# A change to a kernel

A Trainium2 kernel in raw Bass. Each change is traced through the code before it is run; then its result is given, and at the end why.

## The inputs

From the reference program:

~~~python
D_MODEL = 1024
BATCH = 1
SEQ = 256
DEPTH = 2
CONV_CH = 512
CONV_WIDTH = 31
RET_HEADS = 4
RET_DK = 128
RET_DV = 256
RET_CHUNK = 128
RET_ROPE_BASE = 10000.0
NSA_HEADS = 8
NSA_GROUPS = 2
NSA_HPG = NSA_HEADS // NSA_GROUPS
NSA_DH = 64
NSA_N_BRANCH = 3
CMP_BLOCK = 32
CMP_STRIDE = 16
CMP_HIDDEN = 256
SEL_BLOCK = 64
SEL_TOPK = 16
SEL_QBLOCK = 64
WINDOW = 512
WIN_QBLOCK = 128
ROPE_THETA = 500000.0
ROT_DIM = NSA_DH // 4
N_EXPERTS = 64
N_EXPERT_GROUPS = 8
TOPK_GROUPS = 4
TOPK = 8
D_EXPERT = 256
D_SHARED = 256
ROUTED_SCALE = 2.5
MOE_TOKEN_BLOCK = 128
N_BRANCHES = 3
DN_ALPHA = (2.0 * DEPTH) ** 0.25
DN_BETA = (8.0 * DEPTH) ** -0.25
LN_EPS = 1e-5
NEG = -1e30
D_IN = sum(IN_WIDTHS)
kernel_name = "hybrid_conv_retnet_nsa_moe_deepnorm"
~~~

The reference program's inputs, by name, type and shape:

~~~text
x: float32 [1, 256, 1024]
positions: int32 [1, 256]
w_in: float32 [2, 1024, 8472]
conv_dw: float32 [2, 31, 512]
conv_db: float32 [2, 512]
conv_ln_g: float32 [2, 512]
conv_ln_b: float32 [2, 512]
conv_w_pw: float32 [2, 512, 1024]
ret_w_o: float32 [2, 1024, 1024]
nsa_pe_k: float32 [2, 32, 64]
nsa_w1_k: float32 [2, 2048, 256]
nsa_w2_k: float32 [2, 256, 64]
nsa_pe_v: float32 [2, 32, 64]
nsa_w1_v: float32 [2, 2048, 256]
nsa_w2_v: float32 [2, 256, 64]
nsa_w_o: float32 [2, 512, 1024]
w_out: float32 [2, 1024, 1024]
ln1_g: float32 [2, 1024]
ln1_b: float32 [2, 1024]
router_w: float32 [2, 1024, 64]
router_b: float32 [2, 64]
moe_w1: float32 [2, 64, 1024, 256]
moe_w3: float32 [2, 64, 1024, 256]
moe_w2: float32 [2, 64, 256, 1024]
shared_w1: float32 [2, 1024, 256]
shared_w3: float32 [2, 1024, 256]
shared_w2: float32 [2, 256, 1024]
ln2_g: float32 [2, 1024]
ln2_b: float32 [2, 1024]
~~~

## The kernel

This version passes the check below. Parts that the changes do not touch are left out, as marked.

~~~python
from contextlib import ExitStack
import numpy as np
import concourse.bass as bass
from concourse import mybir
F32 = mybir.dt.float32
I32 = mybir.dt.int32
F32R = mybir.dt.float32r
ALU = mybir.AluOpType
ACT = mybir.ActivationFunctionType
AX = mybir.AxisListType
P = 128
L = 2
T = 256
TT = T // P
D = 1024
KD = D // P
CH = 512
KC = CH // P
TAPS = 31
RH, RDK, RDV = 4, 128, 256
NH, NG, DH = 8, 2, 64
HPG = NH // NG
CB, CS = 32, 16
NCMP = (T - CB) // CS + 1
CHID = 256
ROT = DH // 4
NE, NEG_, TOPG, TOPK = 64, 8, 4, 8
FE = 256
SCALE_ROUTED = 2.5
ALPHA = (2.0 * L) ** 0.25
EPS = 1e-5
NEG = -1e30
BANK = 512
WIDTHS = (CH, CH, RH * RDK, RH * RDK, RH * RDV, RH * RDV, NH * DH) + (NG * DH,) * 6 + (NH * 3, 3 * D)
(Z_CA, Z_CB, Z_RQ, Z_RK, Z_RV, Z_RG, Z_NQ, Z_KC, Z_VC, Z_KS, Z_VS, Z_KW, Z_VW, Z_NG, Z_MG, D_IN) = \
    [sum(WIDTHS[:i]) for i in range(len(WIDTHS) + 1)]
FULL_BLOCKS = D_IN // BANK
LAST_COLS = D_IN - FULL_BLOCKS * BANK
ITEMS = ["in"] * (FULL_BLOCKS + 1) + ["conv_pw", "ret_o0", "ret_o1", "w1_k", "w1_v",
                                      "nsa_o", "out0", "out1"]
RING = 2
SLOT = KD * BANK
EXPERT = 3 * KD * FE
E_SLOTS = 4
CAP = 64
PAIRS = NE // 2
ROUNDS = T // CAP
MAX_MORE = T * TOPK // CAP
E_ALL = NE + 1
Z0 = RING * SLOT
ARENA = max(Z0 + TT * D_IN, E_SLOTS * EXPERT)
CHAN_ROWS = TAPS + 3
RF = RDK // 2
NF = ROT // 2
FR = RF + NF
CONSTS = {"ident": P, "decay": RH * T, "mask": 2 * P, "cmp_add": TT * NCMP, "cmp_01": TT * NCMP, "freq": FR,
          "before": P, "ones": P, "count": T + CAP}
def shape_constants():
# ... lines 59 to 73 left out
    out["freq"] = np.tile(np.concatenate([ret, nsa])[None], (P, 1))
    out["before"] = (p[:, None] < p[None, :])
    out["ones"] = np.ones((P, P))
    out["count"] = np.tile(np.arange(1, T + CAP + 1)[None], (P, 1))
    return np.concatenate([out[k].reshape(P, n).astype(f) for k, n in CONSTS.items()], 1)
class Counts:
    def __init__(self, engine):
        self.engine = engine
        self.at = {}
    def done(self, ins, sem):
        ins.then_inc(sem, 1)
        self.at[sem.name] = self.at.get(sem.name, 0) + 1
        self.engine.wait_ge(sem, self.at[sem.name])
def build(nc, a, out):
    with ExitStack() as ctx:
        def sb(name, shape, dt=F32):
            return ctx.enter_context(nc.sbuf_tensor(name, shape, dt))
        def sem(name):
            return ctx.enter_context(nc.semaphore(name))
        consts = sb("consts", [P, sum(CONSTS.values())])
        c_at = dict(zip(CONSTS, np.cumsum([0] + list(CONSTS.values())).tolist()))
        def const(name):
            return consts[:, c_at[name]:c_at[name] + CONSTS[name]]
        ident = const("ident")
# ... lines 98 to 106 left out
        yT = sb("yT", [P, KD, T])
# ... lines 108 to 114 left out
        blocks_kv = shared_buf[:, 0:CB * NG * NCMP].rearrange("p (v c g n) -> p v c g n", v=2, c=CB // 2, g=NG)
        u_pad = shared_buf[:, 0:KC * (TAPS - 1 + T)].rearrange("p (k t) -> p k t", k=KC)
        E = sb("E", [P, 2, 4 * T])
        conv_acc = E[:, 0, :].rearrange("p (k t) -> p k t", k=KC)
        PT = sb("PT", [P, 4 * T])
        ret_p = PT[:, 0:2 * 3 * P].rearrange("p (b c) -> p b c", b=2)
        chan = sb("chan", [P, KC, CHAN_ROWS])
        chan_raw = E[0:CHAN_ROWS, 1, 0:CH]
        pe_raw = E[0:CB, 1, CH:CH + 2 * DH].rearrange("p (v d) -> p v d", v=2)
        peT = sb("peT", [DH, 2, CB])
        w2_kv = sb("w2_kv", [P, 2, 2, DH])
        hidT = sb("hidT", [P, 2, 2, NG * NCMP])
        hid = PT[0:NG * NCMP, 0:2 * CHID]
        k_cmp = sb("k_cmp", [NG * NCMP, DH])
        k_cmpT = sb("k_cmpT", [DH, NG * NCMP])
        v_cmp = sb("v_cmp", [NCMP, NG, DH])
        pcT = yT[0:NCMP, :, :].rearrange("p k t -> p (k t)").rearrange("p (t h q) -> p t h q", t=TT, h=NH)
        Ec = sb("Ec", [P, TT, NH, NCMP])
        pos_i = sb("pos_i", [P, TT + 1], I32)
        pos = sb("pos", [P, TT + 1])
        cos = sb("cos", [P, TT + 1, FR])
        sin = sb("sin", [P, TT + 1, FR])
# ... lines 137 to 155 left out
        product = yT[:, 0:2, :].rearrange("p k t -> p (k t)")
        hidden = qkT[:, 0, :, :]
        hiddenT = qkT[:, 1, :, :]
        ps = ctx.enter_context(nc.psum_tensor("ps", [P, 8, BANK], F32))
        def banks(b, n):
            return ps[:, b:b + n, :].rearrange("p b n -> p (b n)")
        pick = E[:, 1, 0:512].rearrange("p (b t a s) -> p b t a s", b=2, t=TT, a=2)
# ... lines 163 to 183 left out
        def lsem(name):
            layer_sems.append(sem(name))
            return layer_sems[-1]
        ring_loaded = [lsem(f"ring_loaded{s}") for s in range(RING)]
        item_done = lsem("item_done")
        chan_loaded, pe_loaded, w2_loaded = lsem("chan_loaded"), lsem("pe_loaded"), lsem("w2_loaded")
        norm_loaded, router_loaded = lsem("norm_loaded"), lsem("router_loaded")
        dve_step, act_step, pool_step = lsem("dve_step"), lsem("act_step"), lsem("pool_step")
# ... lines 192 to 204 left out
        y_taken = lsem("y_taken")
        ret_roped, nsa_roped = lsem("ret_roped"), lsem("nsa_roped")
        qk_turned, qk_ready = lsem("qk_turned"), lsem("qk_ready")
        ret_scores, ret_masked, ret_o, ret_o_copied = \
            lsem("ret_scores"), lsem("ret_masked"), lsem("ret_o"), lsem("ret_o_copied")
        ret_gated, ret_turned, yT_act, yT_dve = \
            lsem("ret_gated"), lsem("ret_turned"), lsem("yT_act"), lsem("yT_dve")
        nq_turned, nq_ready, nk_turned, nk_act, nk_dve = \
            lsem("nq_turned"), lsem("nq_ready"), lsem("nk_turned"), lsem("nk_act"), lsem("nk_dve")
        blocks_ready, hid_ready, hid_turned = lsem("blocks_ready"), lsem("hid_ready"), lsem("hid_turned")
        kv_cmp_done, kv_cmp_ready, k_cmp_turned, k_cmp_ready = \
            lsem("kv_cmp_done"), lsem("kv_cmp_ready"), lsem("k_cmp_turned"), lsem("k_cmp_ready")
        cmp_scores, cmp_shifted, cmp_exp, cmp_p, cmp_turned, cmp_pT, cmp_o = \
            [lsem(f"cmp_{n}") for n in ("scores", "shifted", "exp", "p", "turned", "pT", "o")]
        at_scores, at_masked, at_max, at_exp, at_turned, at_pT, at_o, at_o_taken = \
            [lsem(f"at_{n}") for n in ("scores", "masked", "max", "exp", "turned", "pT", "o", "o_taken")]
        nsa_ready, nsa_turned, nsa_oT = lsem("nsa_ready"), lsem("nsa_turned"), lsem("nsa_oT")
        m_ready, m_turned, mT_act, mT_dve = lsem("m_ready"), lsem("m_turned"), lsem("mT_act"), lsem("mT_dve")
        x1_ready, x1_turned, x1T_act, x1T_dve = \
            lsem("x1_ready"), lsem("x1_turned"), lsem("x1T_act"), lsem("x1T_dve")
        out_done = lsem("out_done")
        router_done, score_ready = lsem("router_done"), lsem("score_ready")
        up_loaded = [lsem(f"up_loaded{s}") for s in range(E_SLOTS)]
        down_loaded = [lsem(f"down_loaded{s}") for s in range(E_SLOTS)]
        up_done = lsem("up_done")
        silu_done = lsem("silu_done")
# ... lines 231 to 252 left out
        at = {name: n for n, name in enumerate(ITEMS)}
        def ring_slot(item):
            return ring[:, item % RING, :]
        w_up = [arena[:, s * 2 * KD * FE:(s + 1) * 2 * KD * FE].rearrange("p (w k f) -> p w k f", w=2, k=KD)
# ... lines 257 to 259 left out
        m_buf = z[:, :, 0:D]
        ret_out = z[:, :, Z_RQ:Z_RQ + RH * RDV]
        nsa_out = z[:, :, Z_NQ:Z_NQ + NH * DH]
        def up_loads(p, m, b):
            return 16 * p + 8 * (1 + b - slot_of(m, b)) + 32
        def down_loads(p, m, b):
            return 8 * p + 4 * (1 + b - slot_of(m, b)) + 16
        def slot_of(m, b):
            return (1 + 2 * m + b) % E_SLOTS
        def pipeline(eng, step):
            def peeled(p):
                step(p, p % 4, lambda d: 0 <= p + d < PAIRS)
            for p in range(2):
                peeled(p)
            with eng.Fori(0, (PAIRS - 4) // 4) as i:
                for j in range(4):
                    step(4 * i + (2 + j), (2 + j) % 4, lambda d: True)
            for p in range(PAIRS - 2, PAIRS + 1):
                peeled(p)
        def further_rounds(eng, step):
            wanted = eng.value_load(listed[0:1, 0:1], min_val=0, max_val=MAX_MORE)
            with eng.Fori(0, MAX_MORE // 8) as a:
                with eng.If(wanted > a * 8):
                    with eng.Fori(0, 2) as i:
                        for m in range(2):
                            with eng.If(wanted > a * 8 + i * 4 + 2 * m):
                                step(a * 4 + i * 2 + (PAIRS + m), m)
        def round_expert(eng, p, b):
            return eng.value_load(listed[0:1, bass.ds(2 * p + (1 + b - 2 * PAIRS), 1)], min_val=0, max_val=NE - 1)
        def round_start(eng, p, b):
            return eng.value_load(listed[0:1, bass.ds(2 * p + (1 + b - 2 * PAIRS + MAX_MORE), 1)], min_val=CAP, max_val=T)
        UNITS = [(br, tt, g) for br in range(2) for tt in range(TT) for g in range(NG)]
        def layer_end(eng, l):
            eng.sem_inc(engine_at_end, 1)
            eng.wait_ge(layer_open, l + 2)
            eng.sem_inc(layer_entered, 1)
        block = ctx.enter_context(nc.Block())
        @block.sync
        def _(sp):
# ... lines 299 to 301 left out
            with sp.Fori(0, L) as l:
# ... lines 303 to 312 left out
                with sp.Fori(0, (FULL_BLOCKS - 2) // 2) as i:
                    for j in range(2):
                        sp.wait_ge(item_done, 2 * i + j + 1)
                        sp.sem_inc(wait_passed, 1)
                        sp.dma_start(ring_slot(j).rearrange("p (k n) -> p k n", k=KD),
# ... lines 318 to 336 left out
                for n in range(FULL_BLOCKS, len(ITEMS)):
# ... lines 338 to 340 left out
                    sp.dma_start(ring_slot(n)[0:parts, 0:k * cols].rearrange("p (k n) -> p k n", k=k), src) \
                        .then_inc(ring_loaded[n % RING], 16)
                def load_up(v, s, w1=None, w3=None):
                    for i, w in enumerate((w1, w3) if w1 is not None else (moe_w1[l, v - 1], moe_w3[l, v - 1])):
                        sp.dma_start(w_up[s][:, i, :, :], w).then_inc(up_loaded[s], 16)
                def load_down(v, s, w2=None):
                    sp.dma_start(w_down[s], w2 if w2 is not None else moe_w2[l, v - 1]).then_inc(down_loaded[s], 16)
                def load_ahead(p, m):
                    sp.wait_ge(pair_up, p + 1)
                    sp.sem_inc(wait_passed, 1)
                    for b in range(2):
                        load_up(2 * p + (5 + b), (2 * m + 5 + b) % E_SLOTS)
                    sp.wait_ge(pair_used, p + 1)
                    sp.sem_inc(wait_passed, 1)
                    for b in range(2):
                        load_down(2 * p + (3 + b), (2 * m + 3 + b) % E_SLOTS)
# ... lines 357 to 374 left out
                def load_more(p, m):
                    sp.wait_ge(pair_up, p - 1)
                    sp.sem_inc(wait_passed, 1)
                    experts = [round_expert(sp, p, b) for b in range(2)]
                    for b in range(2):
                        load_up(None, slot_of(m, b), moe_w1[l, experts[b]], moe_w3[l, experts[b]])
                    sp.wait_ge(pair_used, p)
                    sp.sem_inc(wait_passed, 1)
                    for b in range(2):
                        load_down(None, slot_of(m, b), moe_w2[l, experts[b]])
# ... lines 385 to 404 left out
        def _(pe):
            def turn_model(src, banks_at, ready=None):
                for t in range(TT):
                    if ready:
                        ready(t)
                    for k in range(KD):
                        last = pe.transpose(ps[:, banks_at + k // 2, (k % 2 * TT + t) * P:(k % 2 * TT + t + 1) * P],
                                            src[:, t, k::KD], ident)
                return last
            def item_ready(n):
                pe.wait_ge(ring_loaded[n % RING], 16 * (n // RING + 1))
            def project(n, pair):
                cols = BANK if n != FULL_BLOCKS else LAST_COLS
                w = ring_slot(n)[:, 0:KD * cols].rearrange("p (k n) -> p k n", k=KD)
                for t in range(TT):
                    for k in range(KD):
                        last = pe.matmul(ps[:, 2 * pair + t, 0:cols], xT[:, k, t * P:(t + 1) * P], w[:, k, :],
                                         start=(k == 0), stop=(k == KD - 1))
                last.then_inc(item_done, 1)
            def full_output(act, k_chunks, half, n, tile_done=None):
                item_ready(n)
                w = ring_slot(n)[:, 0:k_chunks * BANK].rearrange("p (k n) -> p k n", k=k_chunks)
                for t in range(TT):
                    for k in range(k_chunks):
                        last = pe.matmul(ps[:, 2 * t + half, :], act[:, k, t * P:(t + 1) * P], w[:, k, :],
                                         start=(k == 0), stop=(k == k_chunks - 1))
                    if tile_done:
                        last.then_inc(tile_done, 1)
                return last
            def wide_output(act, n):
                item_ready(n)
                w = ring_slot(n).rearrange("p (k n) -> p k n", k=KC)
                for t in range(TT):
                    for h in range(2):
                        for k in range(KC):
                            last = pe.matmul(ps[:, 2 * t + h, :], act[:, k, t * P:(t + 1) * P],
                                             w[:, k, h * BANK:(h + 1) * BANK], start=(k == 0), stop=(k == KC - 1))
                return last
            pe.wait_ge(boot, 32)
            pe.wait_ge(layer_open, 1)
            with pe.Fori(0, L) as l:
                turn_model(x, 4).then_inc(x_turned, 1)
                pe.wait_ge(xT_act, 1)
                pe.wait_ge(xT_dve, 1)
                def start_block(n):
                    item_ready(n)
                    if n >= 2:
                        pe.wait_ge(z_written, n - 1)
                    project(n, n % 2)
# ... lines 454 to 499 left out
                pe.wait_ge(z_written, FULL_BLOCKS + 1)
                wide_output(yT, at["conv_pw"]).then_inc(item_done, 1)
                def ret_score(h):
                    pe.wait_ge(qk_ready, h + 1)
                    if h >= 2:
                        pe.wait_ge(ret_masked, h - 1)
                    pe.matmul(ps[:, 4 + h % 2, 0:T], qkT[:, h, 1, 0:P], qkT[:, h, 0, :], start=True, stop=True)
                    pe.matmul(ps[:, 4 + h % 2, T:T + P], qkT[:, h, 1, P:T], qkT[:, h, 0, P:T],
                              start=True, stop=True).then_inc(ret_scores, 1)
                def ret_values(h):
                    pe.wait_ge(ret_masked, h + 1)
                    if h >= 2:
                        pe.wait_ge(ret_o_copied, h - 1)
                    o = ps[:, 6 + h % 2, :]
                    v = [z[:, t, Z_RV + h * RDV:Z_RV + (h + 1) * RDV] for t in range(TT)]
                    pe.matmul(o[:, 0:RDV], ret_p[:, h % 2, 0:P], v[0], start=True, stop=True)
                    pe.matmul(o[:, RDV:2 * RDV], ret_p[:, h % 2, P:2 * P], v[0], start=True, stop=False)
                    pe.matmul(o[:, RDV:2 * RDV], ret_p[:, h % 2, 2 * P:3 * P], v[1], start=False, stop=True) \
                        .then_inc(ret_o, 1)
                ret_score(0)
                for h in range(RH):
# ... lines 521 to 526 left out
                pe.wait_ge(yT_dve, 1)
                pe.wait_ge(y_taken, 1)
                full_output(yT, KD, 0, at["ret_o0"]).then_inc(item_done, 1)
                full_output(yT, KD, 1, at["ret_o1"]).then_inc(item_done, 1)
                pe.wait_ge(nsa_roped, 1)
                for t in range(TT):
# ... lines 533 to 544 left out
                def scores(u):
                    br, t, g = UNITS[u]
                    keys = (t + 1) * P
                    if u >= 2:
                        pe.wait_ge(at_masked, u - 1)
                    for h in range(HPG):
                        c = h * keys
                        last = pe.matmul(ps[:, 2 * (u % 2) + c // BANK, c % BANK:c % BANK + keys],
                                         nqT[:, t, g * HPG + h, :], nkT[:, br, g, 0:keys], start=True, stop=True)
                    last.then_inc(at_scores, 1)
                def turn_probs(u):
                    br, t, g = UNITS[u]
                    pe.wait_ge(at_exp, u + 1)
                    if u >= 1:
                        pe.wait_ge(at_pT, u)
                    e = E[:, u % 2, 0:HPG * (t + 1) * P].rearrange("p (h k) -> p h k", h=HPG)
                    for kc in range(t + 1):
                        for h in range(HPG):
                            last = pe.transpose(ps[:, 4 + kc, h * P:(h + 1) * P], e[:, h, kc * P:(kc + 1) * P], ident)
                    last.then_inc(at_turned, 1)
                def values(u):
                    br, t, g = UNITS[u]
                    pe.wait_ge(at_pT, u + 1)
                    if u >= 2:
                        pe.wait_ge(at_o_taken, u - 1)
                    off = (Z_VS, Z_VW)[br] + g * DH
                    for h in range(HPG):
                        for kc in range(t + 1):
                            last = pe.matmul(ps[:, 6 + u % 2, h * DH:(h + 1) * DH],
                                             PT[:, (kc * HPG + h) * P:(kc * HPG + h + 1) * P],
                                             z[:, kc, off:off + DH], start=(kc == 0), stop=(kc == t))
                    last.then_inc(at_o, 1)
                pe.wait_ge(nk_act, 2)
                pe.wait_ge(y_taken, 2)
                scores(0)
                scores(1)
                pe.wait_ge(nk_dve, 2)
                for u in range(len(UNITS)):
                    turn_probs(u)
                    if u + 2 < len(UNITS):
                        scores(u + 2)
                    values(u)
                pe.wait_ge(blocks_ready, 16)
                pe.wait_ge(at_o_taken, len(UNITS))
                for v, name in enumerate("kv"):
                    n = at[f"w1_{name}"]
                    item_ready(n)
                    w = ring_slot(n).rearrange("p (c h) -> p c h", c=CB // 2)
                    for c in range(CB // 2):
                        last = pe.matmul(ps[0:NG * NCMP, 6, v * CHID:(v + 1) * CHID], blocks_kv[:, v, c, :, :], w[:, c, :],
                                         start=(c == 0), stop=(c == CB // 2 - 1))
                    last.then_inc(item_done, 1)
                pe.wait_ge(hid_ready, 1)
                for v in range(2):
                    for half in range(2):
                        c = v * CHID + half * P
                        last = pe.transpose(ps[:, 7, (2 * v + half) * 32:(2 * v + half) * 32 + NG * NCMP],
                                            hid[:, c:c + P], ident[0:NG * NCMP, 0:NG * NCMP])
                last.then_inc(hid_turned, 1)
                pe.wait_ge(hid_ready, 2)
                pe.wait_ge(w2_loaded, 32)
                for half in range(2):
                    pe.matmul(ps[0:NG * NCMP, 4, 0:DH], hidT[:, 0, half, :], w2_kv[:, 0, half, :],
                              start=(half == 0), stop=(half == 1))
                for g in range(NG):
                    for half in range(2):
                        last = pe.matmul(ps[0:NCMP, 5, g * DH:(g + 1) * DH],
                                         hidT[:, 1, half, g * NCMP:(g + 1) * NCMP], w2_kv[:, 1, half, :],
                                         start=(half == 0), stop=(half == 1))
# ... lines 614 to 635 left out
                                         start=True, stop=True)
                last.then_inc(cmp_o, 1)
                pe.wait_ge(nsa_ready, 1)
                for k in range(KC):
                    for t in range(TT):
                        last = pe.transpose(ps[:, 4 + k // 2, (k % 2 * TT + t) * P:(k % 2 * TT + t + 1) * P],
                                            z[:, t, Z_NQ + k:Z_NQ + NH * DH:KC], ident)
                last.then_inc(nsa_turned, 1)
                pe.wait_ge(nsa_oT, 1)
                wide_output(yT, at["nsa_o"]).then_inc(item_done, 1)
                pe.wait_ge(m_ready, 1)
                turn_model(m_buf, 4).then_inc(m_turned, 1)
                pe.wait_ge(mT_act, 1)
                pe.wait_ge(mT_dve, 1)
                for h in range(2):
                    full_output(xT, KD, h, at[f"out{h}"], out_done)
                turn_model(x, 4, lambda t: pe.wait_ge(x1_ready, t + 1)).then_inc(x1_turned, 1)
                pe.wait_ge(x1T_act, 1)
                pe.wait_ge(x1T_dve, 1)
# ... lines 655 to 660 left out
                def up(s, t):
                    w13 = w_up[s].rearrange("p w k f -> p k w f")
                    for k in range(KD):
                        last = pe.matmul(ps[:, 4 + t, :], xT[:, k, t * P:(t + 1) * P], w13[:, k, :, :],
                                         start=(k == 0), stop=(k == KD - 1))
                    last.then_inc(up_done, 1)
                def turn_hidden():
                    for j in range(2):
                        for t in range(TT):
                            last = pe.transpose(ps[:, 6, (j * TT + t) * P:(j * TT + t + 1) * P],
                                                hidden[:, t, j::2], ident)
                    last.then_inc(hidden_turned, 1)
# ... lines 673 to 694 left out
                last.then_inc(pair_used, 1)
                def turn_picks(q, m, experts=None):
                    pe.wait_ge(pick_ready, q + 1)
                    for t in range(TT):
# ... lines 699 to 709 left out
                def gather(q, m):
                    pe.wait_ge(pickT_ready, q + 1)
                    for k in range(KD):
                        for t in range(TT):
                            last = pe.matmul(ps[:, 4 + k // 4, (k % 4) * P:(k % 4 + 1) * P], x[:, t, k::KD],
                                             pick[:, m % 2, t, :, :], start=(t == 0), stop=(t == TT - 1))
                    last.then_inc(gathered, 1)
                def pair_up_products(m):
                    for k in range(KD):
                        for b in range(2):
                            w13 = w_up[slot_of(m, b)].rearrange("p w k f -> p k w f")
                            last = pe.matmul(ps[b * CAP:(b + 1) * CAP, 6, :], xg[:, m % 2, k, b * CAP:(b + 1) * CAP],
                                             w13[:, k, :, :], start=(k == 0), stop=(k == KD - 1))
                    last.then_inc(pair_up, 1)
                def turn_pair_hidden():
                    for j in range(2):
                        last = pe.transpose(ps[:, 6, j * P:(j + 1) * P], h_pair[:, j::2], ident)
                    last.then_inc(h_turned, 1)
                def pair_down(m, h):
                    for j in range(2):
                        for b in range(2):
                            last = pe.matmul(ps[b * CAP:(b + 1) * CAP, 7, :], hT[:, m % 2, j, b * CAP:(b + 1) * CAP],
                                             w_down[slot_of(m, b)][:, j, h * BANK:(h + 1) * BANK],
                                             start=(j == 0), stop=(j == 1))
                    return last
                def scatter(m, h):
                    for t in range(TT):
                        for part in range(2):
                            last = pe.matmul(ps[:, 2 * t + h, :], pickT[:, m, t * P:(t + 1) * P], y_slots[:, part, :],
                                             start=False, stop=True, skip_group_check=True)
                    return last
# ... lines 741 to 799 left out
        def _(act):
            act.wait_ge(layer_open, 1)
            with act.Fori(0, L) as l:
                c = Counts(act)
                def copy(dst, src, signal=act_step):
                    c.done(act.activation(dst, src, ACT.Copy), signal)
                xT_flat = xT[:, :, :].rearrange("p k t -> p (k t)")
# ... lines 807 to 809 left out
                def z_block(n):
                    cols = BANK if n != FULL_BLOCKS else LAST_COLS
                    act.wait_ge(item_done, n + 1)
                    pair = 2 * (n % 2)
                    copy(z[:, :, n * BANK:n * BANK + cols], ps[:, pair:pair + 2, 0:cols], z_written)
# ... lines 815 to 830 left out
                with act.Fori(0, (FULL_BLOCKS - 4) // 2) as i:
                    for j in range(2):
                        act.wait_ge(item_done, 2 * i + j + 5)
                        act.activation(z[:, :, bass.ds(i * (2 * BANK) + (j + 4) * BANK, BANK)],
                                       ps[:, 2 * j:2 * j + 2, :], ACT.Copy).then_inc(z_written, 1)
# ... lines 836 to 838 left out
                def root(n, first=0):
                    act.wait_ge(var_ready, c.at.get(std_ready.name, 0) + 1)
                    c.done(act.activation(rstd[:, first:n], rstd[:, first:n], ACT.Sqrt), std_ready)
                for h in range(RH):
# ... lines 843 to 853 left out
                for h in range(RH):
                    act.wait_ge(ret_o, h + 1)
                    copy(ret_out[:, :, h * RDV:(h + 1) * RDV],
                         ps[:, 6 + h % 2, :].rearrange("p (t v) -> p t v", t=TT), ret_o_copied)
# ... lines 858 to 870 left out
                def exps(u):
                    br, t, g = UNITS[u]
                    keys = (t + 1) * P
                    act.wait_ge(at_max, u + 1)
                    for h in range(HPG):
                        e = E[:, u % 2, h * keys:(h + 1) * keys]
                        c.done(act.activation(e, e, ACT.Exp, bias=negmax[:, (u % 2) * HPG + h:(u % 2) * HPG + h + 1],
                                              accum_out=den[:, u, h:h + 1]), at_exp if h == HPG - 1 else act_step)
                def probs(u):
                    n = HPG * (UNITS[u][1] + 1) * P
                    act.wait_ge(at_turned, u + 1)
                    if u >= 1:
                        act.wait_ge(at_o, u)
                    copy(PT[:, 0:n], banks(4, 2)[:, 0:n], at_pT)
                exps(0)
                exps(1)
                for u in range(len(UNITS)):
                    probs(u)
                    if u + 2 < len(UNITS):
                        exps(u + 2)
                act.wait_ge(item_done, at["w1_v"] + 1)
                c.done(act.activation(hid, ps[0:NG * NCMP, 6, :], ACT.Silu), hid_ready)
                act.wait_ge(hid_turned, 1)
                copy(hidT[:, :, :, :], ps[:, 7, 0:4 * 32].rearrange("p (v h n) -> p v h n", v=2, h=2)[:, :, :, 0:NG * NCMP],
                     hid_ready)
                act.wait_ge(k_cmp_turned, 1)
                copy(k_cmpT[:, :], ps[0:DH, 6, 0:NG * NCMP], k_cmp_ready)
                act.wait_ge(cmp_shifted, 1)
                c.done(act.activation(Ec[:, :, :, :], Ec[:, :, :, :], ACT.Exp), cmp_exp)
                act.wait_ge(cmp_turned, 1)
                for t in range(TT):
                    copy(pcT[:, t, :, :].rearrange("p h q -> p (h q)"), banks(2 * t, 2)[0:NCMP, :], cmp_pT)
                act.wait_ge(nsa_turned, 1)
                copy(yT_flat[:, 0:2 * BANK], banks(4, 2), nsa_oT)
# ... lines 905 to 912 left out
                def silu(t):
                    act.activation(silu_a[:, t, :], ps[:, 4 + t, 0:FE], ACT.Silu).then_inc(silu_done, 1)
                def copy_hidden():
                    act.activation(hiddenT.rearrange("p j t -> p (j t)"), ps[:, 6, :], ACT.Copy) \
                        .then_inc(hiddenT_ready, 1)
# ... lines 918 to 922 left out
                def copy_gathered(q, m):
                    act.wait_ge(gathered, q + 1)
                    act.activation(xg[:, m % 2, :, :].rearrange("p k s -> p (k s)"), banks(4, 2), ACT.Copy) \
                        .then_inc(xg_ready, 1)
                def pair_silu_of(p):
                    act.wait_ge(pair_up, p + 1)
                    act.activation(silu_pair, ps[:, 6, 0:FE], ACT.Silu).then_inc(pair_silu, 1)
                def gated_output(m, h, signal):
                    g = (m - 1) % 4
                    act.activation(y_slots[:, 0, :], ps[:, 7, :], ACT.Copy, scale=slot_gate[:, g:g + 1]) \
                        .then_inc(signal, 1)
                def pair_step(p, m, has):
                    if has(-1):
                        act.wait_ge(y0_done, p)
                        gated_output(m, 0, y0_part)
                    if has(0):
                        pair_silu_of(p)
                    if has(-1):
                        act.wait_ge(pair_used, p + 1)
                        gated_output(m, 1, y1_part)
                    if has(1):
                        copy_gathered(p + 1, (m + 1) % 4)
                copy_gathered(0, 0)
                pipeline(act, pair_step)
                def pair_round(p, m):
                    copy_gathered(p, m)
                    pair_silu_of(p)
                    act.wait_ge(y0_done, p + 1)
                    gated_output(m + 1, 0, y0_part)
                    act.wait_ge(pair_used, p + 2)
                    gated_output(m + 1, 1, y1_part)
# ... lines 954 to 958 left out
        def _(dve):
            dve.wait_ge(layer_open, 1)
            with dve.Fori(0, L) as l:
                c = Counts(dve)
                def do(ins, signal=dve_step):
                    c.done(ins, signal)
                def tt(dst, in0, in1, op, signal=dve_step):
                    do(dve.tensor_tensor(dst, in0, in1, op), signal)
                def rope(x1, x2, co, si, tmp, signal=dve_step):
                    tt(tmp[0], x1, co, ALU.mult)
                    tt(tmp[1], x2, si, ALU.mult)
                    tt(tmp[2], x2, co, ALU.mult)
                    tt(tmp[3], x1, si, ALU.mult)
                    tt(x1, tmp[0], tmp[1], ALU.subtract)
                    tt(x2, tmp[2], tmp[3], ALU.add, signal)
                def mean_rstd(n, first=0):
                    do(dve.tensor_scalar(rstd[:, first:n], mv[:, first:n, 1], EPS, None, ALU.add), var_ready)
                    dve.wait_ge(std_ready, c.at[var_ready.name])
                    do(dve.reciprocal(rstd[:, first:n], rstd[:, first:n]))
                xT_flat = xT[:, :, :].rearrange("p k t -> p (k t)")
# ... lines 979 to 1004 left out
                for k in range(KC):
                    dve.tensor_scalar(conv_acc[:, k, :], u_pad[:, k, 0:T], chan[:, k, 0:1], chan[:, k, TAPS:TAPS + 1],
                                      ALU.mult, ALU.add).then_inc(conv_tap, 1)
                with dve.Fori(0, (TAPS - 1) // 2) as i:
                    for j in range(2):
# ... lines 1010 to 1033 left out
                             nsa_roped if (t, off) == (TT - 1, Z_KW) else dve_step)
                dve.wait_ge(conv_back, 1)
                for t in range(TT):
                    do(dve.bn_stats(stats[:, t, :], ps[:, 4 + t, :]))
                    do(dve.bn_aggr(mv[:, t, :], stats[:, t, :]))
                mean_rstd(TT)
                for t in range(TT):
                    do(dve.tensor_scalar(z[:, t, Z_CA:Z_CA + CH], ps[:, 4 + t, :], mv[:, t, 0:1], rstd[:, t:t + 1],
                                         ALU.subtract, ALU.mult), conv_normed if t == TT - 1 else dve_step)
                def merge(branch, signal):
                    for t in range(TT):
                        gate = z[:, t, Z_MG + branch * D:Z_MG + (branch + 1) * D]
                        last = t == TT - 1
                        if branch == 0:
                            tt(m_buf[:, t, :], gate, banks(2 * t, 2), ALU.mult, y_taken if last else dve_step)
                        else:
                            tt(E[:, t, :], gate, banks(2 * t, 2), ALU.mult, y_taken if last else dve_step)
                    if branch:
                        tt(m_buf, m_buf, E[:, :, :], ALU.add, signal)
                dve.wait_ge(item_done, at["conv_pw"] + 1)
                dve.wait_ge(gates_ready, 1)
                merge(0, None)
                def decay_scores(h):
                    dve.wait_ge(ret_scores, h + 1)
                    if h >= 2:
                        dve.wait_ge(ret_o, h - 1)
                    tt(ret_p[:, h % 2, 0:T], ps[:, 4 + h % 2, 0:T], decay[:, h, :], ALU.mult)
                    tt(ret_p[:, h % 2, T:T + P], ps[:, 4 + h % 2, T:T + P], decay[:, h, 0:P], ALU.mult, ret_masked)
                def norm_heads(first, end, signal):
                    mean_rstd(end * TT, first * TT)
                    dve.wait_ge(ret_gate_ready, 1)
                    for h in range(first, end):
                        for t in range(TT):
                            i = h * TT + t
                            o = ret_out[:, t, h * RDV:(h + 1) * RDV]
                            do(dve.tensor_scalar(o, o, mv[:, i, 0:1], rstd[:, i:i + 1], ALU.subtract, ALU.mult))
                    o = ret_out[:, :, first * RDV:end * RDV]
                    tt(o, o, z[:, :, Z_RG + first * RDV:Z_RG + end * RDV], ALU.mult, signal)
# ... lines 1072 to 1076 left out
                    dve.wait_ge(ret_o_copied, h + 1)
                    for t in range(TT):
                        i = h * TT + t
                        do(dve.bn_stats(stats[:, i, :], ret_out[:, t, h * RDV:(h + 1) * RDV]))
                        do(dve.bn_aggr(mv[:, i, :], stats[:, i, :]))
                    if h % 2:
                        norm_heads(h - 1, h + 1, ret_gated)
                dve.wait_ge(ret_turned, 1)
                do(dve.tensor_copy(yT_flat[:, 2 * BANK:], banks(6, 2)), yT_dve)
                dve.wait_ge(item_done, at["ret_o1"] + 1)
                merge(1, dve_step)
                dve.wait_ge(nk_turned, 1)
                for v in range(2):
                    do(dve.tensor_copy(cT[:, v, :, :].rearrange("p g t -> p (g t)"), ps[0:DH, 6 + v, :]), nk_dve)
                def blocks(v, g):
                    by_stride = cT[:, v, g, :].rearrange("p (m s) -> p s m", s=CS)
                    for c2 in range(CB // CS):
                        for odd in range(2):
                            rows, half = slice(odd * DH, (odd + 1) * DH), CS // 2
                            tt(blocks_kv[rows, v, c2 * half:(c2 + 1) * half, g, :],
                               by_stride[:, odd::2, c2:c2 + NCMP],
                               peT[:, v, c2 * CS + odd:(c2 + 1) * CS:2].unsqueeze(2).to_broadcast([DH, half, NCMP]),
                               ALU.add, blocks_ready)
                def mask_scores(u):
                    br, t, g = UNITS[u]
                    keys = (t + 1) * P
                    dve.wait_ge(at_scores, u + 1)
                    if u >= 2:
                        dve.wait_ge(at_turned, u - 1)
                    e = E[:, u % 2, 0:HPG * keys].rearrange("p (h k) -> p h k", h=HPG)
                    sc = banks(2 * (u % 2), 2)[:, 0:HPG * keys].rearrange("p (h k) -> p h k", h=HPG)
                    mk = mask[:, 2 * P - keys:2 * P].unsqueeze(1).to_broadcast([P, HPG, keys])
                    tt(e, sc, mk, ALU.add, at_masked)
                    do(dve.tensor_reduce(negmax[:, (u % 2) * HPG:(u % 2 + 1) * HPG], e, AX.X, ALU.max, negate=True),
                       at_max)
                def add_output(u):
                    br, t, g = UNITS[u]
                    dve.wait_ge(at_o, u + 1)
                    w = coef[:, 0:HPG]
                    do(dve.reciprocal(w, den[:, u, :]))
                    tt(w, w, gate3[:, t, g * HPG:(g + 1) * HPG, br + 1], ALU.mult)
                    o = nsa_out[:, t, g * HPG * DH:(g + 1) * HPG * DH]
                    dst = product[:, 0:HPG * DH] if br else o
                    tt(dst.rearrange("p (h d) -> p h d", h=HPG), ps[:, 6 + u % 2, 0:HPG * DH].rearrange("p (h d) -> p h d", h=HPG),
                       w.unsqueeze(2).to_broadcast([P, HPG, DH]), ALU.mult, at_o_taken)
                    if br:
                        tt(o, o, dst, ALU.add)
# ... lines 1124 to 1150 left out
                       cmp_p if t == TT - 1 else dve_step)
                do(dve.reciprocal(coef[:, :], coef[:, :]))
                tt(coef[:, :].rearrange("p (t h) -> p t h", t=TT), coef[:, :].rearrange("p (t h) -> p t h", t=TT),
                   gate3[:, :, :, 0], ALU.mult)
                dve.wait_ge(cmp_o, 1)
                for t in range(TT):
                    tt(product.rearrange("p (h d) -> p h d", h=NH), ps[:, 6 + t, :].rearrange("p (h d) -> p h d", h=NH),
                       coef[:, t * NH:(t + 1) * NH].unsqueeze(2).to_broadcast([P, NH, DH]), ALU.mult)
                    tt(nsa_out[:, t, :], nsa_out[:, t, :], product, ALU.add, nsa_ready if t == TT - 1 else dve_step)
                dve.wait_ge(item_done, at["nsa_o"] + 1)
                merge(2, m_ready)
                dve.wait_ge(m_turned, 1)
                do(dve.tensor_copy(xT_flat[:, 2 * BANK:], banks(6, 2)), mT_dve)
                def residual_norm(which, signal, ready=None):
                    for h in range(2):
                        for t in range(TT):
                            if ready:
                                ready(h, t)
                            half = x[:, t, h * BANK:(h + 1) * BANK]
                            do(dve.scalar_tensor_tensor(out=half, in0=half, scalar=ALPHA, in1=ps[:, 2 * t + h, :],
                                                        op0=ALU.mult, op1=ALU.add))
                            do(dve.bn_stats(stats[:, 2 * t + h, :], half))
                    for t in range(TT):
                        do(dve.bn_aggr(mv[:, t, :], stats[:, 2 * t:2 * t + 2, :].rearrange("p a b -> p (a b)")))
                    mean_rstd(TT)
                    for t in range(TT):
                        do(dve.scalar_tensor_tensor(out=x[:, t, :], in0=x[:, t, :], scalar=mv[:, t, 0:1],
                                                    in1=norm[:, 2 * which, :], op0=ALU.subtract, op1=ALU.mult))
                        do(dve.scalar_tensor_tensor(out=x[:, t, :], in0=x[:, t, :], scalar=rstd[:, t:t + 1],
                                                    in1=norm[:, 2 * which + 1, :], op0=ALU.mult, op1=ALU.add), signal)
                dve.wait_ge(norm_loaded, 64)
                residual_norm(0, x1_ready, lambda h, t: dve.wait_ge(out_done, 2 * h + t + 1))
                dve.wait_ge(x1_turned, 1)
                do(dve.tensor_copy(xT_flat[:, 2 * BANK:], banks(6, 2)), x1T_dve)
# ... lines 1185 to 1249 left out
                def make_picks(q, m):
                    shape = [P, TT, 2, CAP]
                    at_e = place[:, :, bass.ds(2 * q, 2)].unsqueeze(3).to_broadcast(shape)
                    dve.tensor_tensor(pick[:, m % 2, :, :, :], slots.unsqueeze(1).unsqueeze(1).to_broadcast(shape), at_e,
                                      ALU.is_equal).then_inc(pick_ready, 1)
                def copy_picks(q, m):
                    dve.wait_ge(pick_turned, q + 1)
                    for b in range(2):
                        rows = slice(b * CAP, (b + 1) * CAP)
                        dve.tensor_copy(slot_gate[rows, m:m + 1], ps[rows, 4, T + b:T + b + 1])
                    dve.tensor_copy(pickT[:, m, :], ps[:, 4, 0:T]).then_inc(pickT_ready, 1)
                def pair_hidden(p):
                    dve.wait_ge(pair_silu, p + 1)
                    dve.tensor_tensor(h_pair, ps[:, 6, FE:2 * FE], silu_pair, ALU.mult).then_inc(h_ready, 1)
                def copy_hidden(p, m):
                    dve.wait_ge(h_turned, p + 1)
                    dve.tensor_copy(hT[:, m % 2, :, :].rearrange("p j s -> p (j s)"), ps[:, 6, 0:2 * P]) \
                        .then_inc(hT_ready, 1)
                def output_rest(m, h, signal):
                    g = (m - 1) % 4
                    dve.scalar_tensor_tensor(out=y_slots[:, 1, :], in0=ps[:, 7, :], scalar=slot_gate[:, g:g + 1],
                                             in1=y_slots[:, 0, :].bitcast(F32), op0=ALU.mult, op1=ALU.subtract) \
                        .then_inc(signal, 1)
# ... lines 1273 to 1314 left out
_INS = ["x", "positions", "w_in", "conv_dw", "conv_db", "conv_ln_g", "conv_ln_b", "conv_w_pw", "ret_w_o",
# ... lines 1316 to 1318 left out
def kernel(**inputs):
# ... lines 1320 to 1325 left out
    for name in _INS + ["consts"]:
        v = _np.ascontiguousarray(shape_constants() if name == "consts" else inputs[name])
        arrays[f"in_{name}_dram"] = v
        args[name] = nc.dram_tensor(f"in_{name}_dram", v.shape, _mybir.dt.from_np(v.dtype), kind="ExternalInput").ap()
    out = nc.dram_tensor("out_0_dram", (1, T, D), _mybir.dt.float32, kind="ExternalOutput").ap()
# ... lines 1331 to 1334 left out
~~~

## The check

Each version is built for the chip and then run in the instruction-level simulator with its race detector on. The run must end, and the outputs must be finite and agree with the reference within bounds. A version can fail by a data race, a semaphore race, a deadlock, NaN or inf, wrong values, a read of memory that it has not written, or a refusal by the build. The simulator fills memory that was never written with NaN and refuses most reads of bytes that still belong to an earlier tile.

## Change 1, to the kernel above

~~~diff
--- before.py
+++ after.py
@@ -124,7 +124,7 @@
         peT = sb("peT", [DH, 2, CB])
         w2_kv = sb("w2_kv", [P, 2, 2, DH])
         hidT = sb("hidT", [P, 2, 2, NG * NCMP])
-        hid = PT[0:NG * NCMP, 0:2 * CHID]
+        hid = PT[:, 0:CHID]
         k_cmp = sb("k_cmp", [NG * NCMP, DH])
         k_cmpT = sb("k_cmpT", [DH, NG * NCMP])
         v_cmp = sb("v_cmp", [NCMP, NG, DH])
@@ -211,13 +211,15 @@
             lsem("ret_gated"), lsem("ret_turned"), lsem("yT_act"), lsem("yT_dve")
         nq_turned, nq_ready, nk_turned, nk_act, nk_dve = \
             lsem("nq_turned"), lsem("nq_ready"), lsem("nk_turned"), lsem("nk_act"), lsem("nk_dve")
-        blocks_ready, hid_ready, hid_turned = lsem("blocks_ready"), lsem("hid_ready"), lsem("hid_turned")
+        blocks_ready, hid_done, hid_ready, hid_turned = \
+            [lsem(n) for n in ("blocks_ready", "hid_done", "hid_ready", "hid_turned")]
         kv_cmp_done, kv_cmp_ready, k_cmp_turned, k_cmp_ready = \
             lsem("kv_cmp_done"), lsem("kv_cmp_ready"), lsem("k_cmp_turned"), lsem("k_cmp_ready")
         cmp_scores, cmp_shifted, cmp_exp, cmp_p, cmp_turned, cmp_pT, cmp_o = \
             [lsem(f"cmp_{n}") for n in ("scores", "shifted", "exp", "p", "turned", "pT", "o")]
         at_scores, at_masked, at_max, at_exp, at_turned, at_pT, at_o, at_o_taken = \
             [lsem(f"at_{n}") for n in ("scores", "masked", "max", "exp", "turned", "pT", "o", "o_taken")]
+        nsa_bank = lsem("nsa_bank")
         nsa_ready, nsa_turned, nsa_oT = lsem("nsa_ready"), lsem("nsa_turned"), lsem("nsa_oT")
         m_ready, m_turned, mT_act, mT_dve = lsem("m_ready"), lsem("m_turned"), lsem("mT_act"), lsem("mT_dve")
         x1_ready, x1_turned, x1T_act, x1T_dve = \
@@ -431,7 +433,7 @@
                     if tile_done:
                         last.then_inc(tile_done, 1)
                 return last
-            def wide_output(act, n):
+            def wide_output(act, n, bank_done=None):
                 item_ready(n)
                 w = ring_slot(n).rearrange("p (k n) -> p k n", k=KC)
                 for t in range(TT):
@@ -439,6 +441,8 @@
                         for k in range(KC):
                             last = pe.matmul(ps[:, 2 * t + h, :], act[:, k, t * P:(t + 1) * P],
                                              w[:, k, h * BANK:(h + 1) * BANK], start=(k == 0), stop=(k == KC - 1))
+                        if bank_done:
+                            last.then_inc(bank_done, 1)
                 return last
             pe.wait_ge(boot, 32)
             pe.wait_ge(layer_open, 1)
@@ -586,22 +590,24 @@
                     values(u)
                 pe.wait_ge(blocks_ready, 16)
                 pe.wait_ge(at_o_taken, len(UNITS))
-                for v, name in enumerate("kv"):
-                    n = at[f"w1_{name}"]
-                    item_ready(n)
-                    w = ring_slot(n).rearrange("p (c h) -> p c h", c=CB // 2)
-                    for c in range(CB // 2):
-                        last = pe.matmul(ps[0:NG * NCMP, 6, v * CHID:(v + 1) * CHID], blocks_kv[:, v, c, :, :], w[:, c, :],
+                w = [ring_slot(at[f"w1_{v}"]).rearrange("p (c h) -> p c h", c=CB // 2) for v in "kv"]
+                for v in "kv":
+                    item_ready(at[f"w1_{v}"])
+                for c in range(CB // 2):
+                    for v in range(2):
+                        last = pe.matmul(ps[v * 64:v * 64 + NG * NCMP, 6, 0:CHID], blocks_kv[:, v, c, :, :], w[v][:, c, :],
                                          start=(c == 0), stop=(c == CB // 2 - 1))
-                    last.then_inc(item_done, 1)
-                pe.wait_ge(hid_ready, 1)
+                last.then_inc(hid_done, 1)
+                pe.wait_ge(hid_done, 1)
+                pe.sem_inc(item_done, 2)
+                pe.wait_ge(hid_ready, 2)
                 for v in range(2):
+                    rows = slice(v * 64, v * 64 + NG * NCMP)
                     for half in range(2):
-                        c = v * CHID + half * P
                         last = pe.transpose(ps[:, 7, (2 * v + half) * 32:(2 * v + half) * 32 + NG * NCMP],
-                                            hid[:, c:c + P], ident[0:NG * NCMP, 0:NG * NCMP])
+                                            hid[rows, half * P:(half + 1) * P], ident[rows, rows])
                 last.then_inc(hid_turned, 1)
-                pe.wait_ge(hid_ready, 2)
+                pe.wait_ge(hid_ready, 3)
                 pe.wait_ge(w2_loaded, 32)
                 for half in range(2):
                     pe.matmul(ps[0:NG * NCMP, 4, 0:DH], hidT[:, 0, half, :], w2_kv[:, 0, half, :],
@@ -642,7 +648,9 @@
                                             z[:, t, Z_NQ + k:Z_NQ + NH * DH:KC], ident)
                 last.then_inc(nsa_turned, 1)
                 pe.wait_ge(nsa_oT, 1)
-                wide_output(yT, at["nsa_o"]).then_inc(item_done, 1)
+                wide_output(yT, at["nsa_o"], nsa_bank)
+                pe.wait_ge(nsa_bank, 2 * TT)
+                pe.sem_inc(item_done, 1)
                 pe.wait_ge(m_ready, 1)
                 turn_model(m_buf, 4).then_inc(m_turned, 1)
                 pe.wait_ge(mT_act, 1)
@@ -888,8 +896,10 @@
                     probs(u)
                     if u + 2 < len(UNITS):
                         exps(u + 2)
-                act.wait_ge(item_done, at["w1_v"] + 1)
-                c.done(act.activation(hid, ps[0:NG * NCMP, 6, :], ACT.Silu), hid_ready)
+                act.wait_ge(hid_done, 1)
+                for v in range(2):
+                    rows = slice(v * 64, v * 64 + NG * NCMP)
+                    c.done(act.activation(hid[rows, :], ps[rows, 6, 0:CHID], ACT.Silu), hid_ready)
                 act.wait_ge(hid_turned, 1)
                 copy(hidT[:, :, :, :], ps[:, 7, 0:4 * 32].rearrange("p (v h n) -> p v h n", v=2, h=2)[:, :, :, 0:NG * NCMP],
                      hid_ready)
@@ -1040,19 +1050,20 @@
                 for t in range(TT):
                     do(dve.tensor_scalar(z[:, t, Z_CA:Z_CA + CH], ps[:, 4 + t, :], mv[:, t, 0:1], rstd[:, t:t + 1],
                                          ALU.subtract, ALU.mult), conv_normed if t == TT - 1 else dve_step)
-                def merge(branch, signal):
-                    for t in range(TT):
-                        gate = z[:, t, Z_MG + branch * D:Z_MG + (branch + 1) * D]
-                        last = t == TT - 1
-                        if branch == 0:
-                            tt(m_buf[:, t, :], gate, banks(2 * t, 2), ALU.mult, y_taken if last else dve_step)
-                        else:
-                            tt(E[:, t, :], gate, banks(2 * t, 2), ALU.mult, y_taken if last else dve_step)
-                    if branch:
-                        tt(m_buf, m_buf, E[:, :, :], ALU.add, signal)
+                def merge(branch, signal, ready):
+                    order = [(h, t) for h in range(2) for t in range(TT)]
+                    for h, t in order if branch < 2 else sorted(order, key=lambda b: b[1]):
+                        ready(h, t)
+                        last = (h, t) == (1, TT - 1)
+                        cols = slice(h * BANK, (h + 1) * BANK)
+                        gate = z[:, t, Z_MG + branch * D + h * BANK:Z_MG + branch * D + (h + 1) * BANK]
+                        product = m_buf[:, t, cols] if branch == 0 else E[:, t, cols]
+                        tt(product, gate, ps[:, 2 * t + h, :], ALU.mult, y_taken if last else dve_step)
+                        if branch:
+                            tt(m_buf[:, t, cols], m_buf[:, t, cols], product, ALU.add, signal if last else dve_step)
                 dve.wait_ge(item_done, at["conv_pw"] + 1)
                 dve.wait_ge(gates_ready, 1)
-                merge(0, None)
+                merge(0, None, lambda h, t: None)
                 def decay_scores(h):
                     dve.wait_ge(ret_scores, h + 1)
                     if h >= 2:
@@ -1083,8 +1094,7 @@
                         norm_heads(h - 1, h + 1, ret_gated)
                 dve.wait_ge(ret_turned, 1)
                 do(dve.tensor_copy(yT_flat[:, 2 * BANK:], banks(6, 2)), yT_dve)
-                dve.wait_ge(item_done, at["ret_o1"] + 1)
-                merge(1, dve_step)
+                merge(1, dve_step, lambda h, t: dve.wait_ge(item_done, at[f"ret_o{h}"] + 1))
                 dve.wait_ge(nk_turned, 1)
                 for v in range(2):
                     do(dve.tensor_copy(cT[:, v, :, :].rearrange("p g t -> p (g t)"), ps[0:DH, 6 + v, :]), nk_dve)
@@ -1157,8 +1167,7 @@
                     tt(product.rearrange("p (h d) -> p h d", h=NH), ps[:, 6 + t, :].rearrange("p (h d) -> p h d", h=NH),
                        coef[:, t * NH:(t + 1) * NH].unsqueeze(2).to_broadcast([P, NH, DH]), ALU.mult)
                     tt(nsa_out[:, t, :], nsa_out[:, t, :], product, ALU.add, nsa_ready if t == TT - 1 else dve_step)
-                dve.wait_ge(item_done, at["nsa_o"] + 1)
-                merge(2, m_ready)
+                merge(2, m_ready, lambda h, t: dve.wait_ge(nsa_bank, 2 * t + h + 1))
                 dve.wait_ge(m_turned, 1)
                 do(dve.tensor_copy(xT_flat[:, 2 * BANK:], banks(6, 2)), mT_dve)
                 def residual_norm(which, signal, ready=None):
~~~

### Trace

1. The hunks in order.
- `hid` becomes `PT[:, 0:CHID]`, used on rows 0:30 and 64:94.
- New semaphores are `hid_done` and `nsa_bank`, both made by `lsem`.
- `wide_output` gains an increment per bank.
- The w1 products interleave k and v into bank 6, columns 0:256. `item_done` then rises by 2, and the transposes into bank 7 read two row ranges.
- `nsa_o` uses `nsa_bank`, then `sem_inc(item_done, 1)`.
- ACT does two Silus.
- `merge` works by half banks, with a `ready` callback at its three calls.

2. Shapes. NCMP = (256-32)/16+1 = 15, so NG*NCMP = 30. The v=0 output is partitions 0:30 (quadrant 0), and v=1 is 64:94 (quadrant 2). Each is 256 fp32 = 1024 bytes of the 2048-byte bank. Start partitions 0 and 64 are legal column tiles.

3. Do the interleaved groups clear each other's bits? The order is c=0 v=0 start, c=0 v=1 start, c=1 v=0, and so on to c=15 v=1 stop. The v=1 start comes while the v=0 group is open. The Trainium skill's PSUM page confines the clearing to bank × quadrants written, so quadrant 2's start leaves quadrant 0 alone. Both groups keep their sums. Different column tiles may also write one bank together.

4. Can both weights be resident? With F = FULL_BLOCKS, `w1_k` is item F+4 and `w1_v` is F+5, so their parities and ring slots differ. `w1_v` replaces `ret_o1` (F+3), whose completion is still signalled alone. Neither load needs the other's product. `nsa_o` (F+6) replaces `w1_k`. The SP wait lines for these items are left out, but PE publishes both at once only after both have been read, so any threshold naming either is met late, never early. PE does not wait for `nsa_o` before that point, so no cycle is visible.

5. Is `item_done` safe when raised by the sequencer? After `ret_o1` it is F+4. The last v=1 matmul raises `hid_done` to 1, `pe.wait_ge(hid_done, 1)` waits for completion, and then the count goes to F+6. Matmuls complete in program order, so v=0 is finished too. For `nsa_o`, `pe.wait_ge(nsa_bank, 2 * TT)` waits for 4, and the count becomes F+7. That avoids the trap of a sequencer increment passing an unfinished matmul.

6. Silu and PT. ACT waits `hid_done >= 1`. PE issued these products after `at_o_taken` reached 8, so the last reads of PT by `values` and the last use of bank 6 are over. ACT writes rows 0:30, waits, then writes 64:94. The transposes wait `hid_ready >= 2`, so both ranges exist; rows 30:64 and 94:128 are not read as hidden values. `copy(hidT)` makes the count 3, matching `pe.wait_ge(hid_ready, 3)`. No printed consumer keeps the old count.

7. Transpose operands. For v=1, `hid[64:94, half*128:...]` is [30,128] and `ident[64:94, 64:94]` is a true 30×30 identity on the same partitions. Outputs are [128,30] at columns 0, 32, 64 and 96 of bank 7. The copy reads v, h, then 30 of each 32, with the same placement as before. K=30 starting at 64 is a legal row position.

8. Do the two row ranges collide in bank 7? The v=0 transposes use row tile 0 and the v=1 ones row tile 64, with no wait between `half=1, v=0` and `half=0, v=1`. All write bank 7 in all quadrants, 30 fp32 columns each. The PSUM page warns that different row tiles may not write one bank at the same time, and reports an error at four or more columns. The addresses are disjoint, and the matmul page gives ordered starts and ends on this queue, but ordered starts can still overlap. So on silicon this is a real exposure. Whether the simulator treats two writes of one in-order engine as a conflict is not settled by any printed line. The question stays open as the main risk.

9. `merge(0)`. Order is (h,t) = (0,0),(0,1),(1,0),(1,1), reading banks 0,2,1,3, after the same two waits. It covers all of `m_buf`. `y_taken` rises to 1 only at (1,1), after all four reads. `signal=None` is never used because branch is 0.

10. `merge(1)`. The first two pieces wait `item_done >= F+3` and read banks 0 and 2 while PE may write 1 and 3 for `ret_o1`. The last two wait F+4. `full_output` half h writes banks 2t+h, so no bank is shared. Does the earlier E write hit live data? Piece (0,1) writes `E[:,1,0:512]`, over the old `chan_raw`, whose values conv had already consumed before the `conv_pw` product. `pe_raw` lies at columns 512:640, touched only by (1,1), which still waits for `ret_o1`. Each addition follows its own product through `done`. `y_taken` becomes 2 at the end.

11. `merge(2)`. Sorting by t gives (0,0),(1,0),(0,1),(1,1), with thresholds 2t+h+1 = 1,2,3,4. `wide_output` raises the count after banks 0,1,2,3 in that order. DVE reads bank 0 while PE fills bank 1. `m_ready` comes with the last addition, after all eight DVE instructions, so `turn_model(m_buf, 4)` sees complete data. The uses of E by the eight `UNITS` ended before `at_o_taken` reached 8. The local name `product` shadows the outer view only inside `merge`.

12. Layer reuse. `hid_done` and `nsa_bank` join `layer_sems` through `lsem`. The clearing lines are not printed. Their last waits are by ACT, DVE and PE before layer end. Each new semaphore is raised by PE alone, and the thresholds repeat per layer from zero: 1 and 4.

13. Arithmetic. The half-bank additions form the same elementwise products and sums, so values are unchanged. SBUF does not grow.

14. Weighing. Counts, banks, quadrants, readiness and lifetimes close. The riskiest new access is the pair of row tiles into bank 7: its bytes are disjoint and it runs on one ordered queue, which likely satisfies the simulator, though it is unguarded on hardware. Its data readiness is closed by `pe.wait_ge(hid_ready, 2)`. The forecast is a pass, with a bank conflict as the alternative.

Verdict before the run: it passes the check (chance of passing: 70 in 100).

### Result

The version failed with a data race.

~~~text
PsumBankConflict: PSUM bank conflict (core 0): PE WRITE(ps) and the earlier PE WRITE(ps) both use PSUM bank 7, partitions 0-31, and nothing orders them: the earlier instruction is PE instruction #612 and engine PE is only synchronized with PE instructions through #610. PSUM collision: two Tensor Engine matmuls from different row tiles (stationary operands at SBUF partitions 0 and 64, tiling mode 32x128) write the same PSUM bank quadrant (partitions 0-127 and 0-127) without ordering. The PE array runs different row tiles of one tiling mode concurrently; on trn2 this is NRT error 1004 (PSUM_COLLISION) at 4 or more fp32 columns per matmul and silently wrong sums at 1-2 columns.
Prior Instruction I-1099 :  PE Matmult out=[dt.float32@ps_set+3616:[[4096, 128], [1, 30]]] in=[dt.float32@consts_set:[[2116, 30], [1, 30]], dt.float32@PT_set+128:[[1024, 30], [1, 128]]] start_tensor_calc=True stop_tensor_calc=True is_transpose=True tile_size=(32, 128) tile_position=(0, 0) 
Current Instruction I-1100 :  PE Matmult out=[dt.float32@ps_set+3648:[[4096, 128], [1, 30]]] in=[dt.float32@consts_set+135488:[[2116, 30], [1, 30]], dt.float32@PT_set+65536:[[1024, 30], [1, 128]]] start_tensor_calc=True stop_tensor_calc=True is_transpose=True tile_size=(32, 128) tile_position=(64, 0) 
~~~

## Trying a fix

Step 8 found this fault: I-1099 is `v=0, half=1`, row tile 0; I-1100 is `v=1, half=0`, row tile 64, both in bank 7. PE is synchronized only through #610, not #612. The repair must order tile 0's completion before tile 64; a `hid_turned` wait keeps the layout.

~~~diff
--- before.py
+++ after.py
@@ -607,5 +607,6 @@
                         last = pe.transpose(ps[:, 7, (2 * v + half) * 32:(2 * v + half) * 32 + NG * NCMP],
                                             hid[rows, half * P:(half + 1) * P], ident[rows, rows])
-                last.then_inc(hid_turned, 1)
+                    last.then_inc(hid_turned, 1)
+                    pe.wait_ge(hid_turned, v + 1)
                 pe.wait_ge(hid_ready, 3)
                 pe.wait_ge(w2_loaded, 32)
@@ -901,5 +902,5 @@
                     rows = slice(v * 64, v * 64 + NG * NCMP)
                     c.done(act.activation(hid[rows, :], ps[rows, 6, 0:CHID], ACT.Silu), hid_ready)
-                act.wait_ge(hid_turned, 1)
+                act.wait_ge(hid_turned, 2)
                 copy(hidT[:, :, :, :], ps[:, 7, 0:4 * 32].rearrange("p (v h n) -> p v h n", v=2, h=2)[:, :, :, 0:NG * NCMP],
                      hid_ready)
~~~

PE now waits for the completion of the `v=0` transposes before it issues the `v=1` ones, so the row tiles cannot overlap in bank 7. ACT waits for 2 and copies only after both pairs. Each increment is ordered after the preceding wait, so the count is safe. The remaining risk is a later fault in the half-bank merges or in left-out users of `item_done`; the printed orders close, so a pass is likely. Chance of passing: 85 in 100.

The patched version passed the check.

The run confirms that the race is gone; the patched version was not run on a chip. The patch cures the fault: PE waits for row tile 0's completion before row tile 64 writes bank 7. A completion wait is not the only repair, as the try's "must" has it: a bank of its own for the second pair would also keep the row tiles apart. The second `hid_turned` wait on PE adds no order beyond `pe.wait_ge(hid_ready, 3)`, since ACT's copy already follows both pairs. Neither hunk was tested alone.

## Why change 1 failed

The deciding rule is in the message and on the Trainium skill's PSUM page: two row tiles of one tiling mode may not write one bank × quadrant at the same time, even at disjoint columns. A chip is therefore exposed too; this kernel was not run on one. In the first kernel all four transposes took `hid` rows 0:30, a single row tile, which protected them.

The trace in hindsight. Step 8 found the exact pair and the rule, then left it open: "Whether the simulator treats two writes of one in-order engine as a conflict is not settled by any printed line." Step 14 turned that doubt into "likely satisfies the simulator". Its claim that banks and quadrants close is false for bank 7. The assumption was that disjoint bytes and one ordered queue suffice. The PSUM page denies both: a collision goes by bank × quadrant, and the warning is about two TensorE writes. The check counts such a conflict as a data race. Steps 1 and 13, and the try after them, also speak of half banks in `merge`: each piece is `BANK` = 512 fp32 columns, a whole bank and half of `D`. This did not decide the run.

Step 3 is sound, but for a reason worth separating: there the products share row position 0 and differ in column tile, writing quadrants 0 and 2. In step 8 the row tiles differ and the quadrants coincide. The patched version keeps the merges, the bank 6 layout and the `hid_done` and `nsa_bank` counts.

To carry over. When a change moves small matmul or transpose operands to other start partitions, list row tile, bank and quadrants of neighbouring PE writes; different row tiles of one tiling mode writing one bank × quadrant need separate banks, or a completion wait or an explicit drain between them, even with disjoint columns on one queue.
